# A change to a kernel

A Trainium2 kernel in raw Bass. Each change is traced through the code before it is run; then its result is given, and at the end why.

## The inputs

From the reference program:

~~~python
D_MODEL = 1024
BATCH = 1
SEQ = 256
DEPTH = 1
MIX_WIDTH = D_MODEL
FNET_WIDTH = MIX_WIDTH // 2
FNET_GROUPS = 4
FNET_GROUP_DIM = FNET_WIDTH // FNET_GROUPS
HEAD_DIM = 64
N_Q_HEADS = (MIX_WIDTH - FNET_WIDTH) // HEAD_DIM
N_KV_HEADS = 2
GQA_GROUP = N_Q_HEADS // N_KV_HEADS
ATTN_WIDTH = N_Q_HEADS * HEAD_DIM
KV_WIDTH = N_KV_HEADS * HEAD_DIM
IN_WIDTH = FNET_WIDTH + ATTN_WIDTH + 2 * KV_WIDTH
D_FF = 2752
GRID_W = 64
AXIS_DIM = HEAD_DIM // 2
ROPE_THETA = 10000.0
Q_BLOCK = 128
EPS = 1e-6
DEPTH_2 = 2
N_A = DEPTH_2 // 2
N_B = DEPTH_2 - N_A
CONV_W = 3
N_HEADS = 8
HEAD_DIM_2 = D_MODEL // N_HEADS
BLOCK = 256
TOPK = 3
Q_CHUNK = 32
ROT_DIM = HEAD_DIM_2 // 4
ROPE_THETA_2 = 500000.0
MEM_LEN = 256
MEM_HEADS = 4
MEM_HEAD_DIM = D_MODEL // MEM_HEADS
D_FF_2 = ((8 * D_MODEL + 3 * 256 - 1) // (3 * 256)) * 256
_drawn_inputs = setup_inputs
def setup_inputs(seed=0):
    out = dict(first_inputs(seed))
    for name, value in second_inputs(seed + 1).items():
        if name != "x":
            out[name + "_2"] = value
    return out
def setup_inputs(seed=0):
    import zlib
    import numpy as np
    out = dict(_drawn_inputs(seed))
    spreads = {}
    factors = {'fnet_b': 2.73,
     'q_norm': 8.0,
     'k_norm': 8.0,
     'norm_mem_2': 8.0,
     'norm_memkv_2': 8.0,
     'norm_ffn_2': 3.566,
     'norm_final_2': 2.799,
     'kv_norm_2': 8.0}
    for name, (base, spread) in spreads.items():
        noise = np.random.default_rng([zlib.crc32(name.encode()), seed]).standard_normal(out[name].shape)
        drawn = base * np.exp(spread * noise) if base else spread * noise
        out[name] = __import__('jax').numpy.asarray(drawn.astype(out[name].dtype))
    for name, factor in factors.items():
        out[name] = (out[name] * factor).astype(out[name].dtype)
    return out
~~~

## The kernel

This version passes the check below. Parts that the changes do not touch are left out, as marked.

~~~python
from contextlib import ExitStack
import numpy as np
import concourse.bass as bass
from concourse import mybir
F32 = mybir.dt.float32
F32R = mybir.dt.float32r
I32 = mybir.dt.int32
ALU = mybir.AluOpType
ACT = mybir.ActivationFunctionType
AX = mybir.AxisListType
P = 128
S = 256
D = 1024
KB = D // P
KP = KB // 2
NT = S // P
TILE = 16
RING = 3
FF = 22
PEEL = 4
EPS = 1e-6
# ... lines 22 to 29 stand in the diff
    ("gu0", FF), ("down0", FF // 2), ("w_in", 5), ("gqa", len(GQA)), ("w_out", KP),
    ("gu1", FF), ("down1", FF // 2), ("conv_in", 12), ("conv_out", KP),
    ("mem0", len(MEM0)), ("mem_o0", KP), ("gu2", FF), ("down2", FF // 2),
    ("moba", len(MOBA)), ("moba_o", KP), ("mem1", len(MEM1)), ("mem_o1", KP), ("gu3", FF), ("down3", FF // 2),
]
WRITES = ["down0", "w_out", "down1", "conv_out", "mem_o0", "down2", "moba_o", "mem_o1", "down3"]
WRITE = {n: i for i, n in enumerate(WRITES)}
DOWNS = {n: i for i, n in enumerate([w for w in WRITES if w.startswith("down")])}
FIRST, COUNT, ROT = {}, {}, {}
_t = _r = 0
for _name, _n in STREAM:
    FIRST[_name], COUNT[_name], ROT[_name] = _t, _n, _r
# ... lines 42 to 60 stand in the diff
           ("norm_mix1", KB), ("norm_mem0", KB), ("norm_mem1", KB), ("norm_memkv0", KB), ("norm_memkv1", KB),
           ("norm_ffn0", KB), ("norm_ffn1", KB), ("norm_final", KB), ("kv_norm", KB), ("conv_w", 3 * KB),
           ("fnet_b", 4), ("q_norm", 1), ("k_norm", 1)]
CONSTS = [("rotate", P), ("head_ones", 2), ("ident", P), ("axial_cos", S), ("axial_sin", S), ("causal", P), ("inv_freq", 1)]
FOURIER = [("dft_feature", 2 * P), ("dft_cos", NT * S), ("dft_sin", NT * S)]
def columns(table):
# ... lines 67 to 74 left out
SUMS = ["x0", "mem", "mix", "ffn2", "mix0", "mem0", "ffn0", "mix1", "mem1", "ffn1", "final"]
SUM = {n: i for i, n in enumerate(SUMS)}
FOLDED = [n for n in SUMS if n not in ("mix0", "final")]
FOLD = {n: i for i, n in enumerate(FOLDED)}
OPERANDS = ["x0", "memkv0", "mix", "ffn2", "mix0", "mem0", "ffn0", "memkv1", "kv", "mix1", "mem1", "ffn1"]
OPERAND = {n: i for i, n in enumerate(OPERANDS)}
GQ_UNITS = [(b, half) for b in range(4) for half in range(2)]
UNITS = {"gqa": 8, "mem0": 4, "moba": 8, "mem1": 4}
UNIT0 = {"gqa": 0, "mem0": 8, "moba": 12, "mem1": 20}
SCALE = {"gqa": GQ_DIM ** -0.5, "mem0": MEM_DIM ** -0.5, "moba": MOBA_DIM ** -0.5, "mem1": MEM_DIM ** -0.5}
# ... lines 85 to 93 left out
def program(nc, weights, x_t, mem_t, vectors, consts, fourier, fnet_w, positions, out_t):
    ctx = ExitStack()
    with ctx:
# ... lines 97 to 100 left out
        raw = [sb(f"raw{i}", [P, TILE, P]) for i in range(RING)]
# ... lines 102 to 105 left out
        work = sb("work", [P, KB, S])
        xn_hi = sb("xn_hi", [P, KB, S], F32R)
        xn_lo = sb("xn_lo", [P, KB, S], F32R)
        mn_hi = sb("mn_hi", [P, KB, S], F32R)
        mn_lo = sb("mn_lo", [P, KB, S], F32R)
        h_hi = sb("h_hi", [P, FF, S], F32R)
        h_lo = sb("h_lo", [P, FF, S], F32R)
        q_t = sb("q_t", [P, KB, S])
        k_t = sb("k_t", [P, KB, S])
# ... lines 115 to 122 left out
        pos = m_cos[:].bitcast(I32)
# ... lines 124 to 138 left out
        gv_t, gk_t, f_w = q_t[:, 4, :], q_t[:, 5, :], q_t[:, 6:8, :].rearrange("p a (b d) -> p (a b) d", d=P)
# ... lines 140 to 160 left out
        landed = [sem(f"weights_landed{i}") for i in range(RING)]
# ... lines 162 to 164 left out
        vec_landed, mem_landed, const_landed = sem("vec_landed"), sem("mem_landed"), sem("const_landed")
        fourier_landed = sem("fourier_landed")
        ones_set, pads_set = sem("ones_set"), sem("pads_set")
        weight_hi, weight_lo = sem("weight_hi"), sem("weight_lo")
# ... lines 169 to 174 left out
        squared, folded, summed = sem("squared"), sem("folded"), sem("summed")
# ... lines 176 to 181 left out
        f_feat, f_feat_copied, f_seq, f_seq_copied, f_out, f_rounded, f_split = (
            sem(n) for n in ("f_feat", "f_feat_copied", "f_seq", "f_seq_copied", "f_out", "f_rounded", "f_split"))
# ... lines 184 to 191 left out
        def plan(kind):
            units = []
            for n in range(UNITS[kind]):
                if kind == "gqa":
                    b, half = GQ_UNITS[n]
                    rows = slice(half * GQ_DIM, (half + 1) * GQ_DIM)
                    units.append(dict(q=[q_t[rows, b, :]], k=[gk_t[rows, :]], v=[v_s[:, :, 0:P]],
                                      rows=rows, blocks=(4 + b, 5 + b), causal=False))
                elif kind == "moba":
                    units.append(dict(q=[q_t[:, n, :]], k=[k_t[:, n, :]], v=[v_s[:, :, n * P:(n + 1) * P]],
                                      rows=slice(0, P), blocks=(n, n + 1), causal=True, v_tile=MOBA.index(("v", n // 2))))
                else:
                    parts = PARTS[kind]
                    units.append(dict(q=[q_t[:, 2 * n + i, :] for i in range(2)],
                                      k=[k_t[:, 2 * n + i, :] for i in range(2)],
                                      v=[v_s[:, :, (2 * n + i) * P:(2 * n + i + 1) * P] for i in range(2)],
                                      rows=slice(0, P), blocks=(2 * n, 2 * n + 2), causal=False,
# ... lines 209 to 211 left out
        def ended(kind, n, i):
            return [piece[0] for piece in PIECES[kind].get(n, ([], []))[i] if piece[-1] == KB]
        block = ctx.enter_context(nc.Block())
        @block.sync
        def _(sp):
            for b in range(KP):
                sp.dma_start(rows_of(raw[0][:], 2 * b, 2 * b + 2), rows_of(weights[0], 2 * b, 2 * b + 2)).then_inc(start_landed[b], 16)
                sp.dma_start(x[:, pair(b), :], x_t[:, pair(b), :]).then_inc(x_landed[b], 16)
            for i in range(2 * (RING - 1)):
# ... lines 221 to 229 stand in the diff
            for name, dst in (("dft_feature", v_s[:, 0, 256:512]), ("dft_cos", v_s[:, 0, 512:1024]),
                              ("dft_sin", v_s[:, 1, 512:1024])):
                a, b = FCOL[name]
                sp.dma_start(dst, fourier[:, a:b]).then_inc(fourier_landed, 16)
            sp.dma_start(f_w, fnet_w).then_inc(fourier_landed, 16)
            with sp.Fori(4, TILES // RING) as i:
                for s in range(RING):
                    sp.wait_ge(weight_lo, RING * i + s - RING + 1)
                    sp.dma_start(raw[s][:], weights[RING * i + s]).then_inc(landed[s], 16)
            for t in range(TILES // RING * RING, TILES):
                sp.wait_ge(weight_lo, t - RING + 1)
                sp.dma_start(raw[t % RING][:], weights[t]).then_inc(landed[t % RING], 16)
            for b in range(KP):
                sp.wait_ge(out_ready, b + 1)
                sp.dma_start(out_t[:, pair(b), :], work[:, pair(b), :]).then_inc(stored, 16)
            sp.wait_ge(stored, 16 * KP)
        @block.gpsimd
        def _(pool):
            pool.memset(ones[:], 1.0).then_inc(ones_set, 1)
            pool.memset(weigh[:, :, 0:1], 1.0).then_inc(ones_set, 1)
            pool.memset(z_s[:, :, 0:2], 0.0).then_inc(pads_set, 1)
            for i, name in enumerate(FOLDED):
# ... lines 252 to 259 stand in the diff
                pe.matmul(out, hi, rhs_hi, start=first, stop=False, skip_group_check=True)
                pe.matmul(out, hi, rhs_lo, start=False, stop=False, skip_group_check=True)
                return pe.matmul(out, lo, rhs_hi, start=False, stop=last, skip_group_check=True)
            def square_tile(t, out, a_hi, a_lo, slot=None, ready=None, beside={}, in_parts=False, ks=(0, KB)):
                slot = t % RING if slot is None else slot
                if ks[0] == 0 and not in_parts:
                    pe.wait_ge(weight_lo, t + 1)
                for k in range(*ks):
                    if ready is not None:
                        for s, value in ready(k):
                            pe.wait_ge(s, value)
# ... lines 271 to 277 left out
            def value_tile(t, out, a_hi, a_lo, beside={}, ks=(0, KB)):
                wh, wl = (w[t % RING][:].rearrange("p (m k) c -> p k m c", m=2) for w in (w_hi, w_lo))
                if ks[0] == 0:
                    pe.wait_ge(weight_lo, t + 1)
# ... lines 282 to 292 left out
            def rotating(name, j, fresh=True):
                r = ROT[name] + j
                if r >= 3 and fresh:
                    pe.wait_ge(drained, r - 2)
                return rot[r % 3]
            def sums(name, ks=None):
# ... lines 299 to 307 stand in the diff
                    for n in range(NT):
                        mm = pe.matmul(stat_bank[:, 0, cols * n:cols * (n + 1)], work[:, k, n * P:(n + 1) * P],
                                       weigh[:, k, 0:cols], start=k == 0 and n == 0, stop=k == blocks - 1,
                                       skip_group_check=True)
                if not ks or ks[1] == blocks:
                    mm.then_inc(summed, 1)
            def spread_diagonal(count, half):
                pe.wait_ge(factor, count)
                for t in range(NT):
                    mm = pe.matmul(stat_bank[:, half, t * P:(t + 1) * P], ones[:], diag[:, t, :], start=True, stop=True)
                mm.then_inc(spread, 1)
# ... lines 319 to 325 stand in the diff
                for j in range(PEEL):
                    ready = operand(name) if j == 0 else None
                    in_parts = n == 0 and j < RING
                    if in_parts and j == 0:
                        ready = lambda k: operand(name)(k) + (
                            [] if k % 2 else [(start_lo, k // 2 + 1)] if k < KB - 2 else [(weight_lo, 1)])
                    elif in_parts:
                        ready = lambda k: {0: [(start_lo, KP - 1 + j)], KB // 2: [(weight_lo, j + 1)]}.get(k, [])
                    square_tile(t0 + j, rotating(phase, j), xn_hi, xn_lo, ready=ready, in_parts=in_parts,
                                beside=norm(name, n == 0).get(j, {}))
                with pe.Fori(0, (FF - PEEL) // 3) as i:
                    for q in range(3):
                        pe.wait_ge(drained, 3 * i + (r0 + PEEL + q - 2))
                        square_tile(3 * i + (t0 + PEEL + q), rot[(r0 + PEEL + q) % 3], xn_hi, xn_lo,
                                    slot=(t0 + PEEL + q) % RING)
            def down(n, early=None, late=None, beside=None):
                t0 = FIRST[f"down{n}"]
                w = WRITE[f"down{n}"]
                def blocks(slot, row, order, start, stop, beside={}):
                    for k, m in order:
                        if (k, m) in beside:
                            beside[k, m]()
                        mm = products(acc[m // 2][:, m % 2, :], w_hi[slot][:, k * KB + m, :], w_lo[slot][:, k * KB + m, :],
                                      h_hi[:, row + k, :], h_lo[:, row + k, :], start and k == 0 and m % 2 == 0, stop and k == 1)
# ... lines 350 to 353 left out
                pe.wait_ge(weight_lo, t0 + 1)
# ... lines 355 to 357 left out
                blocks(t0 % RING, 0, by_row, True, False)
                if early:
                    early()
                with pe.Fori(0, FF // 2 // 3) as i:
                    for q in range(3):
                        pe.wait_ge(weight_lo, 3 * i + (t0 + 2 + q))
                        pe.wait_ge(h_split, 6 * i + (FF * n + 2 * (2 + q)))
                        blocks((t0 + 1 + q) % RING, 6 * i + 2 * (1 + q), by_row, False, False)
                if late:
                    late()
                pe.wait_ge(weight_lo, t0 + FF // 2)
                pe.wait_ge(h_split, FF * n + FF)
                blocks((t0 + FF // 2 - 1) % RING, FF - 2, [(k, m) for m in range(KB) for k in range(2)], False, True,
                       beside or {})
            def residual(name, ready):
                pe.wait_ge(written, KP * WRITE[name])
                for b in range(KP):
                    square_tile(FIRST[name] + b, acc[b], h_hi, h_lo, ready=ready if b == 0 else None)
            def part(kind, j, ks=(0, KB), **more):
# ... lines 377 to 383 stand in the diff
                    value_tile(t, out, *src, ks=ks, beside=more.get("beside", {}))
                else:
                    square_tile(t, out, *src, ks=ks, **more)
            def rotate_group(what, j):
                g, part_t = ROPES.index((what, j)), k_t if what == "k" else q_t
                pe.wait_ge(drained, ROT["moba"] + MOBA.index((what, j)) + 1)
# ... lines 390 to 395 left out
            def attention(kind):
                u0, units = UNIT0[kind], plan(kind)
                def pieces(n, i):
                    for piece in PIECES[kind].get(n, ([], []))[i]:
                        if piece in ROPES:
                            rotate_group(*piece)
                        else:
                            part(kind, piece[0], ks=piece[1:])
                def scores(n):
# ... lines 405 to 409 left out
                    if kind == "moba":
                        pe.wait_ge(rope_done, ROPES.index(("q", n // 2)) + 1)
                    if kind == "gqa":
# ... lines 413 to 421 left out
                for n, a in enumerate(units):
                    u = u0 + n
                    pieces(n, 0)
# ... lines 425 to 432 left out
                    if n + 2 < len(units):
                        scores(n + 2)
                    pieces(n, 1)
                    if "v_tile" in a:
                        pe.wait_ge(drained, ROT[kind] + a["v_tile"] + 1)
# ... lines 438 to 443 stand in the diff
                            mm = pe.matmul(acc[3][:, i, q0:S], val[:, kt, :], probs_t[u % 2][:, kt, q0:S],
                                           start=kt == 0, stop=kt == NT - 1, skip_group_check=True)
                    mm.then_inc(a_out, 1)
            gate_up(0, "x0")
            down(0, early=lambda: sums("mem"), late=lambda: spread_factor("mem"))
            pe.wait_ge(const_landed, CONST_DMAS)
            qk = [gk_t, q_t[:, 0:2, :], q_t[:, 2:4, :]]
            qk_sq = [work[:, 4, :], work[:, 5, :], work[:, 6, :], scratch[:, 6, :], scratch[:, 7, :]]
# ... lines 452 to 469 left out
            def head_partners(g):
# ... lines 471 to 473 left out
                dst = stat_bank[:, 0, :] if g == 0 else stat_bank[:]
                pe.matmul(dst, c("rotate"), qk[g], start=True, stop=True).then_inc(qk_rotated, 1)
            def feature_sums(g):
# ... lines 477 to 479 left out
                for n in range(NT):
                    mm = pe.matmul(rot[1][:, n, :], work[:, g, n * P:(n + 1) * P], dft_feature, start=True, stop=True)
                mm.then_inc(f_feat, 1)
            for j in range(5):
                square_tile(FIRST["w_in"] + j, rotating("w_in", j), xn_hi, xn_lo, ready=operand("mix") if j == 0 else None,
# ... lines 485 to 491 left out
            part("gqa", 0, ks=(0, 2))
            pe.wait_ge(drained, ROT["w_in"] + 5)
            for g in range(4):
# ... lines 495 to 505 left out
                    head_partners(g + 1)
                part("gqa", 0, ks=((2, 3), (3, 4), (4, 6), (6, 8))[g])
                pe.wait_ge(f_seq_copied, g + 1)
                if g:
                    pe.wait_ge(f_split, g)
# ... lines 511 to 517 stand in the diff
            down(1)
            for j in range(COUNT["conv_in"]):
                square_tile(FIRST["conv_in"] + j, rotating("conv_in", j), xn_hi, xn_lo, ready=operand("mix0") if j == 0 else None,
                            beside={1: {5: lambda: spread_factor("mix0")}, 2: {5: lambda: spread_diagonal(SUM["mix0"] + 2, 0)}}.get(j, {}))
                if j == 0:
                    sums("mix0")
            residual("conv_out", lambda k: [(y_split, k // 2 + 1)])
            def memory_attention(layer):
                kind = f"mem{layer}"
                first = PARTS[kind].index(("q", 0))
                for j in range(AHEAD[kind]):
                    part(kind, j, ready=operand(kind) if j == first else None, beside=norm(kind).get(j, {}))
# ... lines 530 to 534 left out
            for j in range(AHEAD["moba"]):
                part("moba", j, ready={0: operand("kv"), 3: operand("mix1")}.get(j),
                     beside={**norm("mix1"), 3: {2: lambda: rotate_group("k", 0), 6: lambda: rotate_group("k", 1)},
                             4: {4: lambda: rotate_group("q", 0)}}.get(j, {}))
            attention("moba")
            residual("moba_o", lambda k: [(a_split, UNIT0["moba"] + k + 1)])
            memory_attention(1)
            gate_up(3, "ffn1")
            down(3, beside={(0, 5): lambda: sums("final", (0, 2)), (0, 7): lambda: sums("final", (2, 4))})
            sums("final", (4, KB))
            spread_factor("final")
        @block.scalar
        def _(act):
# ... lines 548 to 550 left out
            def split(t, slot=None, turn=None):
# ... lines 552 to 555 left out
                act.wait_ge(landed[slot], 16 * turn)
                if not isinstance(t, int) or t >= RING:
                    act.wait_ge(tile_done, t - (RING - 1))
                act.activation(w_hi[slot][:], raw[slot][:], ACT.Copy).then_inc(weight_hi, 1)
            def after(t):
                split(t + RING)
            def round_pair(b, src, gain, hi):
                for k in range(2 * b, 2 * b + 2):
                    e = act.activation(hi[:, k, :], src[:, k, :], ACT.Copy, scale=v(gain, k))
                e.then_inc(rounded, 1)
            def square_pair(b, src):
                act.activation(work[:, pair(b), :], src[:, pair(b), :], ACT.Square).then_inc(squared, 1)
            def squares(name, src):
                if SUM[name]:
                    act.wait_ge(summed, SUM[name])
                for b in range(KP):
                    square_pair(b, src)
            def stream(write, gain, name):
                for b in range(KP):
                    act.wait_ge(written, KP * WRITE[write] + b + 1)
                    round_pair(b, x, gain, xn_hi)
# ... lines 577 to 579 left out
            def gate_up(n):
                t0, r0 = FIRST[f"gu{n}"], ROT[f"gu{n}"]
                def tile(t, j, buf, slot, turn):
# ... lines 583 to 586 left out
                    act.activation(h_hi[:, j, :], gu_s[buf][:, 0, :], ACT.Copy).then_inc(h_rounded, 1)
# ... lines 588 to 592 left out
                with act.Fori(0, (FF - PEEL) // 3) as i:
# ... lines 594 to 596 left out
            def down_splits(n):
                t0 = FIRST[f"down{n}"]
                with act.Fori(0, FF // 2 // 3) as i:
# ... lines 600 to 602 left out
            def attention(kind):
                u0, units, scale = UNIT0[kind], plan(kind), SCALE[kind]
                def exponentials(n):
                    u, a = u0 + n, units[n]
                    act.wait_ge(a_max, u + 1)
                    if u >= 2:
                        act.wait_ge(a_turned, u - 1)
                    for t in range(NT):
                        keys = (t + 1) * P if a["causal"] else S
                        e = act.activation(probs[u % 2][:, t, 0:keys], acc[u % 2][:, t, 0:keys], ACT.Exp, scale=scale,
                                           bias=small[:, u % 2, 1, t:t + 1], accum_out=small[:, u % 2, 2, t:t + 1])
# ... lines 614 to 619 stand in the diff
                        for j in ended(kind, n, 0):
                            after(FIRST[kind] + j)
                    act.wait_ge(a_turned, u + 1)
                    if u >= 2:
                        act.wait_ge(a_out, u - 1)
                    if a["causal"]:
# ... lines 626 to 634 left out
                    b0, b1 = a["blocks"]
                    act.activation(h_hi[a["rows"], b0:b1, :], acc[3][a["rows"], 0:b1 - b0, :], ACT.Copy).then_inc(a_rounded, 1)
            def start(i, tile, k0, k1, last):
                act.wait_ge(start_landed[i], 16)
                act.activation(rows_of(w_hi[tile][:], k0, k1), rows_of(raw[tile][:], k0, k1),
                               ACT.Copy).then_inc(weight_hi if last else start_hi, 1)
            act.wait_ge(vec_landed, 16)
            for b in range(KP):
                start(b, 0, 2 * b, 2 * b + 2, b == KP - 1)
                act.wait_ge(x_landed[b], 16)
                round_pair(b, x, "ffn1_norm", xn_hi)
# ... lines 646 to 654 left out
            for b in range(KP):
                round_pair(b, mem, "norm_memkv0", mn_hi)
# ... lines 657 to 660 left out
            for g in range(3):
                act.wait_ge(drained, ROT["w_in"] + g + 1)
                src = gk_t if g == 0 else q_t[:, 2 * g - 2:2 * g, :]
                dst = (work[:, 4, :], work[:, 5:7, :], scratch[:, 6:8, :])[g]
                act.activation(dst, src, ACT.Square).then_inc(qk_squared, 1)
# ... lines 666 to 675 left out
            for g in range(4):
                act.wait_ge(f_seq, g + 1)
                if g >= 2:
                    act.wait_ge(f_out, g - 1)
                act.activation(probs_t[g % 2][:, 0, :], rot[2][:, 0, :], ACT.Copy).then_inc(f_seq_copied, 1)
                if g < 3:
                    features_copied(g + 1)
                act.wait_ge(f_out, g + 1)
# ... lines 684 to 690 stand in the diff
            gate_up(1)
            after(FIRST["down1"])
            act.wait_ge(trig_ready, 1)
            act.activation(m_sin[:], scratch[0:32, 6, :], ACT.Sin).then_inc(trig_done, 1)
            act.activation(m_cos[:], scratch[0:32, 7, :], ACT.Sin).then_inc(trig_done, 1)
            down_splits(1)
            stream("down1", "gain2", "mix0")
            after(FIRST["conv_in"] - 1)
            for p in range(KP):
                for j in range(3):
                    after(FIRST["conv_in"] + 3 * p + j)
                act.wait_ge(y_whole, p + 1)
# ... lines 703 to 709 stand in the diff
            after(FIRST["gu2"] - 1)
            gate_up(2)
            after(FIRST["down2"])
            for b in range(KP):
                round_pair(b, mem, "norm_memkv1", mn_hi)
            down_splits(2)
            stream("down2", "kv_norm", "mix1")
            after(FIRST["moba"] - 1)
# ... lines 718 to 729 stand in the diff
            after(FIRST["gu3"] - 1)
            gate_up(3)
            for t in range(FIRST["down3"], TILES - RING):
                after(t)
            act.wait_ge(summed, SUM["final"])
            for b in range(KP):
                act.wait_ge(written, KP * WRITE["down3"] + b + 1)
                square_pair(b, x)
            for k in range(KB):
                e = act.activation(q_t[:, k, :], x[:, k, :], ACT.Copy, scale=v("norm_final", k))
            e.then_inc(out_gained, 1)
        @block.vector
        def _(dve):
# ... lines 743 to 747 left out
            def split(t, slot=None):
# ... lines 749 to 753 left out
                dve.tensor_tensor(w_lo[slot][:], raw[slot][:], w_hi[slot][:].bitcast(F32), ALU.subtract).then_inc(weight_lo, 1)
            def after(t):
                split(t + RING - 1)
            def rest_pair(name, b, src, gain, hi, lo):
                dve.wait_ge(rounded, KP * OPERAND[name] + b + 1)
                for k in range(2 * b, 2 * b + 2):
                    e = dve.scalar_tensor_tensor(lo[:, k, :], src[:, k, :], v(gain, k), hi[:, k, :].bitcast(F32),
                                                 ALU.mult, ALU.subtract)
                e.then_inc(split_done, 1)
            def stream(write, gain, name, scale=1.0):
                for b in range(KP + 1):
                    if b < KP:
# ... lines 766 to 769 left out
                        dve.scalar_tensor_tensor(x[:, pair(b), :], acc[b][:], scale, x[:, pair(b), :],
                                                 ALU.mult, ALU.add).then_inc(written, 1)
                    if b and gain:
                        rest_pair(name, b - 1, x, gain, xn_hi, xn_lo)
                    if write not in DOWNS and b < KP - 1:
                        after(FIRST[write] + b)
            def inverse_root(n, done=None):
                m, y, t = (root[:, i, 0:n] for i in range(3))
                link(dve.tensor_scalar(y.bitcast(I32), m.bitcast(I32), 1, None, ALU.logical_shift_right))
                link(dve.tensor_scalar(y.bitcast(I32), y.bitcast(I32), -1.0, ROOT_GUESS, ALU.mult, ALU.add))
                for step in range(ROOT_STEPS):
                    link(dve.tensor_tensor(t, y, y, ALU.mult))
                    link(dve.scalar_tensor_tensor(t, t, -0.5, m, ALU.mult, ALU.mult))
                    e = dve.scalar_tensor_tensor(y, t, 1.5, y, ALU.add, ALU.mult)
# ... lines 784 to 791 left out
            def factors(name, col):
                dve.wait_ge(summed, SUM[name] + 1)
                link(dve.tensor_scalar(root[:, 0, 0:NT], stat_bank[:, 0, 0:NT], 1.0 / D, EPS, ALU.mult, ALU.add))
# ... lines 795 to 797 left out
            def spread_to(name, r):
                dve.wait_ge(spread, SUM[name] + (2 if SUM[name] > SUM["mix0"] else 1))
                dve.tensor_copy(r[:], stat_bank[:, 1, :]).then_inc(spread_read, 1)
                dve.wait_ge(spread_read, SUM[name] + 1)
            def gate_up(n, name):
# ... lines 803 to 809 left out
                def rest(j, buf, count):
                    dve.wait_ge(h_rounded, count)
                    dve.tensor_tensor(h_lo[:, j, :], gu_s[buf][:, 0, :], h_hi[:, j, :].bitcast(F32), ALU.subtract).then_inc(h_split, 1)
# ... lines 813 to 824 left out
                with dve.Fori(0, (FF - PEEL) // 3) as i:
# ... lines 826 to 832 left out
            def down_splits(n):
                t0 = FIRST[f"down{n}"]
                with dve.Fori(0, FF // 2 // 3) as i:
                    for q in range(3):
                        t = t0 + 1 + q + RING - 1
                        split(3 * i + t, t % RING)
# ... lines 839 to 852 stand in the diff
                g, part_t = ROPES.index((what, j)), k_t if what == "k" else q_t
                head = part_t[0:32, pair(j), :]
                tmp = work[0:32, 0:2, :]
                if g == 0:
                    dve.wait_ge(trig_done, 2)
                dve.wait_ge(rope_rotated, g + 1)
                dve.tensor_tensor(head, head, both(m_cos[:], 2, 32), ALU.mult)
                link(dve.tensor_tensor(tmp, stat_bank[0:32], both(m_sin[:], 2, 32), ALU.mult))
                dve.tensor_tensor(head, head, tmp, ALU.add).then_inc(rope_done, 1)
            def attention(kind):
                u0, units, scale = UNIT0[kind], plan(kind), SCALE[kind]
                def maxima(n):
# ... lines 865 to 867 left out
                    if a["causal"]:
                        own = [acc[u % 2][:, t, t * P:(t + 1) * P] for t in range(NT)]
                        dve.tensor_tensor(own[0], own[0], c("causal"), ALU.add)
                        link(dve.tensor_tensor(own[1], own[1], c("causal"), ALU.add))
# ... lines 872 to 885 left out
                    e.then_inc(a_probs, 1)
                def rest(n):
                    u, a = u0 + n, units[n]
                    b0, b1 = a["blocks"]
                    dve.wait_ge(a_rounded, u + 1)
# ... lines 891 to 911 stand in the diff
                rest(len(units) - 1)
            def start(tile, k0, k1, sem_hi, count, sem_lo):
                dve.wait_ge(sem_hi, count)
                dve.tensor_tensor(rows_of(w_lo[tile][:], k0, k1), rows_of(raw[tile][:], k0, k1),
                                  rows_of(w_hi[tile][:], k0, k1).bitcast(F32), ALU.subtract).then_inc(sem_lo, 1)
            dve.wait_ge(vec_landed, 16)
            for b in range(KP):
                start(0, 2 * b, 2 * b + 2, *((start_hi, b + 1, start_lo) if b < KP - 1 else (weight_hi, 1, weight_lo)))
                rest_pair("x0", b, x, "ffn1_norm", xn_hi, xn_lo)
            for t in range(1, RING):
                start(t, 0, KB // 2, start_hi, KP - 1 + t, start_lo)
                start(t, KB // 2, KB, weight_hi, t + 1, weight_lo)
# ... lines 924 to 926 left out
            dve.wait_ge(const_landed, CONST_DMAS)
# ... lines 928 to 931 left out
            for b in range(KP):
                rest_pair("memkv0", b, mem, "norm_memkv0", mn_hi, mn_lo)
# ... lines 934 to 937 left out
            def qkf(j):
                src = rot[(ROT["w_in"] + j) % 3]
                dve.wait_ge(tile_done, FIRST["w_in"] + j + 1)
                if j == 0:
                    dve.tensor_tensor(gk_t, src[:, 0, :], r_x[:], ALU.mult)
                    e = dve.tensor_tensor(gv_t, src[:, 1, :], r_x[:], ALU.mult)
                else:
                    dst = q_t[:, 2 * j - 2:2 * j, :] if j < 3 else work[:, 2 * j - 6:2 * j - 4, :]
                    e = dve.tensor_tensor(dst, src[:], both(r_x[:]), ALU.mult)
# ... lines 947 to 951 left out
            def head_group(g):
                return q_t[:, 5:6, :] if g == 0 else q_t[:, 2 * g - 2:2 * g, :]
# ... lines 954 to 958 left out
            def head_rope(g):
                part_t, n = head_group(g), 1 if g == 0 else 2
                tmp = work[:, 4:4 + n, :]
# ... lines 962 to 964 left out
                dve.tensor_tensor(part_t, part_t, tmp, ALU.add).then_inc(qk_done, 1)
            def group_rest(g):
                dve.wait_ge(f_rounded, g + 1)
                dve.scalar_tensor_tensor(h_lo[:, g, :], acc[3][:, 1, :], v("fnet_b", g), h_hi[:, g, :].bitcast(F32),
                                         ALU.add, ALU.subtract).then_inc(f_split, 1)
# ... lines 970 to 973 left out
            link(dve.tensor_scalar(root[:, 0, :], stat_bank[:, 0, 0:2 * GQ_HEADS], 1.0 / GQ_DIM, EPS, ALU.mult, ALU.add))
# ... lines 975 to 981 left out
            head_rope(1)
            group_rest(0)
            head_rope(2)
            group_rest(1)
            after(FIRST["w_in"] + 4)
# ... lines 987 to 993 stand in the diff
            gate_up(1, "ffn2")
            after(FIRST["down1"])
            turn, red, quarter = scratch[0:32, 5, :], scratch[0:32, 6, :], scratch[0:32, 7, :]
            freq = con[0:32, CCOL["inv_freq"][0]:CCOL["inv_freq"][1]]
            link(dve.tensor_copy(turn, pos))
            link(dve.tensor_scalar(red, turn, freq, None, ALU.mult))
            link(dve.tensor_scalar(turn, red, 1.0 / TWO_PI, ROUND, ALU.mult, ALU.add))
            link(dve.tensor_scalar(turn, turn, ROUND, None, ALU.subtract))
            for piece in TURN:
                link(dve.scalar_tensor_tensor(red, turn, -piece, red, ALU.mult, ALU.add))
            link(dve.scalar_tensor_tensor(quarter, red, -1.0, red, ALU.mult, ALU.max))
            link(dve.tensor_scalar(red, red, -PI_BELOW, PI_BELOW, ALU.max, ALU.min))
            dve.tensor_scalar(quarter, quarter, -1.0, float(np.pi / 2), ALU.mult, ALU.add).then_inc(trig_ready, 1)
            down_splits(1)
            stream("down1", "gain2", "mix0", 0.5)
            after(FIRST["conv_in"] - 1)
            dve.wait_ge(summed, SUM["mix0"] + 1)
            sq = stat_bank[:, 0, 0:2 * NT].rearrange("p (t w) -> p t w", w=2)
            link(dve.tensor_scalar(root[:, 0, 0:NT], sq[:, :, 0], 1.0 / D, EPS, ALU.mult, ALU.add))
            link(dve.tensor_scalar(root[:, 2, 0:NT], root[:, 0, 0:NT], EPS, None, ALU.mult))
            link(dve.scalar_tensor_tensor(root[:, 0, NT:2 * NT], sq[:, :, 1], 1.0 / D, root[:, 2, 0:NT], ALU.mult, ALU.add))
# ... lines 1015 to 1019 left out
            dve.wait_ge(spread, SUM["mix0"] + 1)
# ... lines 1021 to 1023 left out
            for p in range(KP):
                for m in range(2):
# ... lines 1026 to 1036 left out
                    for w in (1, 0):
                        link(dve.scalar_tensor_tensor(tap, z[:, w:S + w], v("conv_w", w * KB + k), tap, ALU.mult, ALU.add))
# ... lines 1039 to 1045 left out
                dve.tensor_tensor(h_lo[:, pair(p), :], tap_s, h_hi[:, pair(p), :].bitcast(F32), ALU.subtract).then_inc(y_split, 1)
                if p == 0:
                    dve.wait_ge(spread, SUM["mix0"] + 2)
                for k in range(2 * p, 2 * p + 2):
                    e = dve.scalar_tensor_tensor(x[:, k, :], x[:, k, :], v("final_norm", k), stat_bank[:, 0, :], ALU.mult, ALU.mult)
            e.then_inc(spread_read, 1)
# ... lines 1052 to 1065 stand in the diff
            stream("mem_o0", "norm_ffn0", "ffn0")
            after(FIRST["gu2"] - 1)
            gate_up(2, "ffn0")
            after(FIRST["down2"])
            for b in range(KP):
                rest_pair("memkv1", b, mem, "norm_memkv1", mn_hi, mn_lo)
            down_splits(2)
            stream("down2", "kv_norm", "kv")
# ... lines 1074 to 1091 stand in the diff
            memory_attention("mem1")
            stream("mem_o1", "norm_ffn1", "ffn1")
            after(FIRST["gu3"] - 1)
            gate_up(3, "ffn1")
            for t in range(FIRST["down3"], TILES - RING + 1):
                after(t)
# ... lines 1098 to 1101 left out
            for b in range(KP):
                dve.tensor_tensor(work[:, pair(b), :], q_t[:, pair(b), :], both(stat_bank[:, 1, :]), ALU.mult).then_inc(out_ready, 1)
def column_blocks(w):
    n = w.shape[1] // (2 * P)
    return w.reshape(KB, P, n, 2, P).transpose(2, 1, 3, 0, 4).reshape(n, P, TILE, P)
# ... lines 1107 to 1109 left out
def gate_up_blocks(gate, up):
    pad = FF * P - gate.shape[1]
    both = [np.pad(a, ((0, 0), (0, pad))).reshape(D, FF, 1, P) for a in (gate, up)]
    return column_blocks(np.concatenate(both, axis=2).reshape(D, 2 * FF * P))
# ... lines 1114 to 1142 left out
def kernel(**inputs):
# ... lines 1144 to 1154 left out
    mem_kv = [column_blocks(w) for w in a["mem_w_kv_2"]]
    tiles = {
# ... lines 1157 to 1160 left out
        "w_in": column_blocks(w_in), "w_out": column_blocks(w_out),
        "conv_in": column_blocks(conv_in), "conv_out": column_blocks(a["conv_w_out_2"][0]),
        "mem_o0": column_blocks(a["mem_w_o_2"][0]), "mem_o1": column_blocks(a["mem_w_o_2"][1]),
        "moba_o": column_blocks(a["moba_w_o_2"][0]),
    }
    key, value = slice(0, KP), slice(KP, 2 * KP)
    moba_kv = column_blocks(a["w_kv_2"])
# ... lines 1168 to 1174 stand in the diff
        tiles[kind] = np.stack([sources[kind][what][i] for what, i in parts])
    weights = np.concatenate([tiles[n] for n, _ in STREAM], axis=0)
    by_block = lambda t: t.reshape(-1, P).T
    vec = {
        "ffn1_norm": a["ffn1_norm"], "mix_norm": a["mix_norm"], "ffn2_norm": a["ffn2_norm"], "final_norm": a["final_norm"],
        "norm_mix0": a["norm_mix_2"][0], "norm_mix1": a["norm_mix_2"][1], "norm_mem0": a["norm_mem_2"][0],
# ... lines 1181 to 1186 left out
    arrays = {
        "weights": weights, "x_t": feature_major(a["x"][0]), "mem_t": feature_major(a["mem_2"][0]),
# ... lines 1189 to 1191 left out
        "positions": np.ascontiguousarray(np.broadcast_to(a["positions_2"].astype(np.int32), (32, S))),
# ... lines 1193 to 1200 left out
~~~

## The check

Each version is built for the chip and then run in the instruction-level simulator with its race detector on. The run must end, and the outputs must be finite and agree with the reference within bounds. A version can fail by a data race, a semaphore race, a deadlock, NaN or inf, wrong values, a read of memory that it has not written, or a refusal by the build. The simulator fills memory that was never written with NaN and refuses most reads of bytes that still belong to an earlier tile.

## Change 1, to the kernel above

~~~diff
--- before.py
+++ after.py
@@ -22,8 +22,9 @@
 GQ_DIM, MEM_DIM, MOBA_DIM = 64, 256, 128
 GQ_HEADS = 10
 MEM0 = [("v", 0), ("q", 0), ("q", 1), ("q", 2), ("q", 3), ("v", 1), ("v", 2), ("v", 3)]
-MOBA = [("k", 0), ("k", 1), ("v", 0), ("q", 0), ("q", 1), ("k", 2), ("q", 2), ("v", 1), ("k", 3), ("q", 3), ("v", 2), ("v", 3)]
-MEM1 = [("k", 0), ("k", 1), ("q", 0), ("q", 1), ("v", 0), ("k", 2), ("q", 2), ("k", 3), ("q", 3), ("v", 1), ("v", 2), ("v", 3)]
+MOBA = [("k", 0), ("k", 1), ("v", 0), ("q", 0), ("q", 1), ("k", 2), ("q", 2), ("v", 1), ("k", 3), ("q", 3), ("v", 2), ("v", 3),
+        ("m", 0), ("m", 1)]
+MEM1 = [("q", 0), ("q", 1), ("v", 0), ("k", 2), ("q", 2), ("k", 3), ("q", 3), ("v", 1), ("v", 2), ("v", 3)]
 GQA = [("k", j) for j in range(KP)]
 PARTS = {"gqa": GQA, "mem0": MEM0, "moba": MOBA, "mem1": MEM1}
 STREAM = [
@@ -42,19 +43,18 @@
     _t += _n
     _r += 0 if _name in WRITE else _n
 TILES = _t
-AHEAD = {"gqa": 1, "mem0": 4, "moba": 5, "mem1": 5}
+AHEAD = {"gqa": 1, "mem0": 4, "moba": 5, "mem1": 3}
 PIECES = {
     "gqa": {0: ([(1, 0, 3)], [(1, 3, 6)]), 1: ([], [(1, 6, 8), (2, 0, 1)]), 2: ([], [(2, 1, 4)]), 3: ([], [(2, 4, 7)]),
             4: ([], [(2, 7, 8), (3, 0, 2)]), 5: ([], [(3, 2, 4)]), 6: ([], [(3, 4, 6)]), 7: ([], [(3, 6, 8)])},
     "mem0": {0: ([(4, 0, 4)], [(4, 4, 8), (5, 0, 4)]), 1: ([], [(5, 4, 8), (6, 0, 4)]), 2: ([], [(6, 4, 8), (7, 0, 5)]),
              3: ([(7, 5, 8)], [])},
-    "moba": {0: ([(5, 0, 2), ("q", 1), (5, 2, 8)], [(6, 0, 8)]),
-             1: ([], [("k", 2), (7, 0, 4), ("q", 2), (7, 4, 6)]),
-             2: ([], [(7, 6, 8), (8, 0, 8)]),
-             3: ([], [(9, 0, 2), ("k", 3), (9, 2, 8), (10, 0, 2), ("q", 3), (10, 2, 4)]),
-             4: ([], [(10, 4, 8), (11, 0, 2)]), 5: ([], [(11, 2, 5)]), 6: ([(11, 5, 8)], [])},
-    "mem1": {0: ([(5, 0, 8), (6, 0, 8), (7, 0, 2)], [(7, 2, 8), (8, 0, 8)]), 1: ([], [(9, 0, 8), (10, 0, 3)]),
-             2: ([], [(10, 3, 8), (11, 0, 4)]), 3: ([(11, 4, 8)], [])},
+    "moba": {0: ([(5, 0, 2), ("q", 1), (5, 2, 8)], [(6, 0, 4), ("k", 2), (6, 4, 8)]), 1: ([], [(7, 0, 2), ("q", 2), (7, 2, 8)]),
+             2: ([], [(8, 0, 8)]), 3: ([], [(9, 0, 2), ("k", 3), (9, 2, 8), (10, 0, 4), ("q", 3), (10, 4, 6)]),
+             4: ([], [(10, 6, 8), (11, 0, 5)]), 5: ([], [(11, 5, 8), (12, 0, 5)]), 6: ([], [(12, 5, 8), (13, 0, 4)]),
+             7: ([], [(13, 4, 8)])},
+    "mem1": {0: ([(3, 0, 8), (4, 0, 8), (5, 0, 2)], [(5, 2, 8), (6, 0, 8)]), 1: ([], [(7, 0, 8), (8, 0, 3)]),
+             2: ([], [(8, 3, 8), (9, 0, 4)]), 3: ([(9, 4, 8)], [])},
 }
 ROPES = [("k", 0), ("k", 1), ("q", 0), ("q", 1), ("k", 2), ("q", 2), ("k", 3), ("q", 3)]
 VECTORS = [("ffn1_norm", KB), ("mix_norm", KB), ("ffn2_norm", KB), ("final_norm", KB), ("norm_mix0", KB),
@@ -221,9 +221,11 @@
                 t, a, b = 1 + i // 2, i % 2 * KB // 2, (i % 2 + 1) * KB // 2
                 sp.dma_start(rows_of(raw[t][:], a, b), rows_of(weights[t], a, b)).then_inc(start_landed[KP + i], 16)
             sp.dma_start(con[:], consts).then_inc(const_landed, 16)
+            for s in range(RING):
+                sp.wait_ge(weight_lo, s + 1)
+                sp.dma_start(raw[s][:], weights[RING + s]).then_inc(landed[s], 16)
             sp.dma_start(mem[:], mem_t).then_inc(mem_landed, 16)
-            sp.dma_start(pos, positions).then_inc(const_landed, 16)
-            with sp.Fori(1, 4) as i:
+            with sp.Fori(2, 4) as i:
                 for s in range(RING):
                     sp.wait_ge(weight_lo, RING * i + s - RING + 1)
                     sp.dma_start(raw[s][:], weights[RING * i + s]).then_inc(landed[s], 16)
@@ -252,8 +254,10 @@
                 for b in range(1, KP):
                     pool.wait_ge(squared, KP * SUM[name] + b + 1)
                     if b > 1:
-                        pool.wait_ge(folded, (KP - 1) * i + b - 1)
+                        pool.wait_ge(folded, KP * i + b - 1)
                     pool.tensor_tensor(work[:, 0:2, :], work[:, 0:2, :], work[:, pair(b), :], ALU.add).then_inc(folded, 1)
+                pool.wait_ge(folded, KP * (i + 1) - 1)
+                pool.tensor_tensor(work[:, 0, :], work[:, 0, :], work[:, 1, :], ALU.add).then_inc(folded, 1)
         @block.tensor
         def _(pe):
             def products(out, hi, lo, rhs_hi, rhs_lo, first, last):
@@ -299,9 +303,9 @@
                 pe.wait_ge(ones_set, 2)
                 if SUM[name]:
                     pe.wait_ge(spread_read, SUM[name])
-                blocks, cols = (2, 1) if name in FOLD else (KB, 2) if name == "mix0" else (KB, 1)
+                blocks, cols = (1, 1) if name in FOLD else (KB, 2) if name == "mix0" else (KB, 1)
                 if name in FOLD:
-                    pe.wait_ge(folded, (KP - 1) * (FOLD[name] + 1))
+                    pe.wait_ge(folded, KP * (FOLD[name] + 1))
                 for k in range(*(ks or (0, blocks))):
                     if name not in FOLD and k % 2 == 0:
                         pe.wait_ge(squared, KP * SUM[name] + k // 2 + 1)
@@ -319,7 +323,7 @@
             def spread_factor(name):
                 spread_diagonal(SUM[name] + (2 if SUM[name] > SUM["mix0"] else 1), 1)
             def norm(name, late=False):
-                return {1: {7 if late else 3: lambda: sums(name)}, 2: {5 if late else 2: lambda: spread_factor(name)}}
+                return {1: {7 if late else 4: lambda: sums(name)}, 2: {5 if late else 3: lambda: spread_factor(name)}}
             def gate_up(n, name):
                 phase = f"gu{n}"
                 t0, r0 = FIRST[phase], ROT[phase]
@@ -377,7 +381,7 @@
                 what = PARTS[kind][j][0]
                 t, out = FIRST[kind] + j, rotating(kind, j, ks[0] == 0)
                 if kind == "moba":
-                    src = (h_hi[:, KB:2 * KB, :], h_lo[:, KB:2 * KB, :]) if what == "q" else (xn_hi, xn_lo)
+                    src = (h_hi[:, KB:2 * KB, :], h_lo[:, KB:2 * KB, :]) if what == "q" else (mn_hi, mn_lo) if what == "m" else (xn_hi, xn_lo)
                 else:
                     src = (xn_hi, xn_lo) if what == "q" else (mn_hi, mn_lo)
                 if what == "v":
@@ -438,6 +442,8 @@
                     pe.wait_ge(a_turned_copied, u + 1)
                     if u:
                         pe.wait_ge(a_split, u)
+                    else:
+                        pe.wait_ge(f_split, 4)
                     for i, val in enumerate(a["v"]):
                         for kt in range(NT):
                             q0 = kt * P if a["causal"] else 0
@@ -511,7 +517,6 @@
                 else:
                     pe.wait_ge(v_copied, 1)
                 pe.matmul(acc[3][:, 1, :], f_w[:, g, :], probs_t[g % 2][:, 0, :], start=True, stop=True).then_inc(f_out, 1)
-            pe.wait_ge(f_split, 4)
             attention("gqa")
             residual("w_out", lambda k: [(f_split, 4)] if k == 0 else [(a_split, UNIT0["gqa"] + 2 * (k - 3))] if k >= 4 else [])
             gate_up(1, "ffn2")
@@ -614,6 +619,7 @@
                     e.then_inc(a_exp, 1)
                 exponentials(0)
                 exponentials(1)
+                after(FIRST[kind] + AHEAD[kind] - 1)
                 for n, a in enumerate(units):
                     u = u0 + n
                     if n == 0:
@@ -684,7 +690,6 @@
                 act.activation(h_hi[:, g, :], acc[3][:, 1, :], ACT.Identity, bias=v("fnet_b", g)).then_inc(f_rounded, 1)
                 if g == 1:
                     after(FIRST["w_in"] + 4)
-            after(FIRST["gqa"])
             attention("gqa")
             stream("w_out", "ffn2_norm", "ffn2")
             after(FIRST["gu1"] - 1)
@@ -703,7 +708,7 @@
                 act.activation(h_hi[:, pair(p), :], tap_s, ACT.Copy).then_inc(y_rounded, 1)
             stream("conv_out", "norm_mem0", "mem0")
             after(FIRST["mem0"] - 1)
-            for j in range(AHEAD["mem0"]):
+            for j in range(AHEAD["mem0"] - 1):
                 after(FIRST["mem0"] + j)
             attention("mem0")
             stream("mem_o0", "norm_ffn0", "ffn0")
@@ -718,12 +723,12 @@
             after(FIRST["moba"])
             for b in range(KP):
                 round_pair(b, x, "norm_mix1", h_hi[:, KB:2 * KB, :])
-            for j in range(1, AHEAD["moba"]):
+            for j in range(1, AHEAD["moba"] - 1):
                 after(FIRST["moba"] + j)
             attention("moba")
             stream("moba_o", "norm_mem1", "mem1")
             after(FIRST["mem1"] - 1)
-            for j in range(AHEAD["mem1"]):
+            for j in range(AHEAD["mem1"] - 1):
                 after(FIRST["mem1"] + j)
             attention("mem1")
             stream("mem_o1", "norm_ffn1", "ffn1")
@@ -839,14 +844,14 @@
             def part(kind, j):
                 what, i = PARTS[kind][j]
                 t, src = FIRST[kind] + j, rot[(ROT[kind] + j) % 3]
-                of_memory = kind != "moba" and what != "q"
+                of_memory = what == "m" if kind == "moba" else what != "q"
                 dve.wait_ge(tile_done, t + 1)
                 if what == "v":
                     col = col_m if of_memory else col_x
                     for n in range(NT):
                         e = dve.tensor_scalar(v_s[:, n, 2 * P * i:2 * P * (i + 1)], src[:, n, :], col[:, n:n + 1], None, ALU.mult)
                 else:
-                    dst = k_t if what == "k" else q_t
+                    dst = q_t if what == "q" else k_t
                     e = dve.tensor_tensor(dst[:, pair(i), :], src[:], both((r_m if of_memory else r_x)[:]), ALU.mult)
                 e.then_inc(drained, 1)
             def turn_group(what, j):
@@ -891,21 +896,27 @@
                     dve.tensor_tensor(h_lo[a["rows"], b0:b1, :], acc[3][a["rows"], 0:b1 - b0, :],
                                       h_hi[a["rows"], b0:b1, :].bitcast(F32), ALU.subtract).then_inc(a_split, 1)
                 def pieces(n, i):
+                    due = []
                     for piece in PIECES[kind].get(n, ([], []))[i]:
                         if piece in ROPES:
                             turn_group(*piece)
                         elif piece[-1] == KB:
+                            for t in due:
+                                after(t)
                             part(kind, piece[0])
-                            after(FIRST[kind] + piece[0])
+                            due = [FIRST[kind] + piece[0]]
+                    for t in due:
+                        after(t)
                 maxima(0)
                 maxima(1)
                 normalise(0)
+                after(FIRST[kind] + AHEAD[kind] - 1)
                 for n in range(len(units)):
                     if n:
                         rest(n - 1)
+                    pieces(n, 0)
                     if n + 1 < len(units):
                         normalise(n + 1)
-                    pieces(n, 0)
                     if n + 2 < len(units):
                         maxima(n + 2)
                     pieces(n, 1)
@@ -987,7 +998,6 @@
             group_rest(2)
             group_rest(3)
             part("gqa", 0)
-            after(FIRST["gqa"])
             attention("gqa")
             stream("w_out", "ffn2_norm", "ffn2")
             after(FIRST["gu1"] - 1)
@@ -1052,14 +1062,16 @@
             stream("conv_out", "norm_mem0", "mem0")
             after(FIRST["mem0"] - 1)
             def memory_attention(kind):
-                part(kind, 0)
+                ahead = PARTS[kind][0][0] != "q"
+                if ahead:
+                    part(kind, 0)
                 after(FIRST[kind])
                 factors(kind, col_x)
                 after(FIRST[kind] + 1)
                 spread_to(kind, r_x)
-                for j in range(1, AHEAD[kind]):
+                for j in range(int(ahead), AHEAD[kind]):
                     part(kind, j)
-                    if j > 1:
+                    if 1 < j < AHEAD[kind] - 1:
                         after(FIRST[kind] + j)
                 attention(kind)
             memory_attention("mem0")
@@ -1074,18 +1086,23 @@
             after(FIRST["moba"] - 1)
             after(FIRST["moba"])
             factors("mix1", col_x)
-            for b in range(KP):
+            after(FIRST["moba"] + 1)
+            def query_operand(b):
                 rest_pair("mix1", b, x, "norm_mix1", h_hi[:, KB:2 * KB, :], h_lo[:, KB:2 * KB, :])
+            query_operand(0)
             spread_to("mix1", r_x)
-            for j in range(AHEAD["moba"]):
-                part("moba", j)
-                if j:
-                    after(FIRST["moba"] + j)
-                if j == 2:
-                    turn_group("k", 0)
-                    turn_group("k", 1)
-                elif j == 3:
-                    turn_group("q", 0)
+            part("moba", 0)
+            for b in range(1, KP):
+                query_operand(b)
+            part("moba", 1)
+            part("moba", 2)
+            turn_group("k", 0)
+            after(FIRST["moba"] + 2)
+            turn_group("k", 1)
+            part("moba", 3)
+            turn_group("q", 0)
+            after(FIRST["moba"] + 3)
+            part("moba", 4)
             attention("moba")
             stream("moba_o", "norm_mem1", "mem1")
             after(FIRST["mem1"] - 1)
@@ -1168,7 +1185,7 @@
     sources = {
         "gqa": {"k": mem_kv[0][key]},
         "mem0": {"q": column_blocks(a["mem_w_q_2"][0]), "v": mem_kv[0][value]},
-        "moba": {"k": moba_kv[key], "q": column_blocks(a["moba_w_q_2"][0]), "v": moba_kv[value]},
+        "moba": {"k": moba_kv[key], "q": column_blocks(a["moba_w_q_2"][0]), "v": moba_kv[value], "m": mem_kv[1][key]},
         "mem1": {"k": mem_kv[1][key], "q": column_blocks(a["mem_w_q_2"][1]), "v": mem_kv[1][value]},
     }
     for kind, parts in PARTS.items():
~~~

### Trace

1. Hunks in order.
   - MOBA gains ("m",0),("m",1); MEM1 loses ("k",0),("k",1). AHEAD["mem1"] becomes 3; the PIECES tables change.
   - SP queue: tiles 3..5 get explicit loads before `mem`; the `pos` load goes; Fori starts at 2. Touches raw, landed, const_landed, pos (m_cos).
   - Pool: one more add per fold; folded counts KP per name. PE `sums`: blocks 1 for folded names.
   - `norm` positions 3→4 and 2→3.
   - PE `part`: "m" reads mn_hi/mn_lo.
   - PE attention: the `f_split` wait moves to u == 0.
   - ACT and DVE: `after` calls move into attention.
   - DVE `part`: of_memory and dst for "m"; `pieces` defers `after`; the moba prologue is reordered.
   - Host: sources gain "m".

2. Tables. MOBA has 14 entries and MEM1 has 10, so the two still hold 24 together and TILES is unchanged. ROT["mem1"] moves by 2 through the computed loop. MOBA pieces 5..13 each end with 8: (5,2,8), (6,4,8), (7,2,8), (8,0,8), (9,2,8), (10,6,8), (11,5,8), (12,5,8), (13,4,8), with starts that join. MEM1 runs 3..9, joined the same way. The rope order inside PIECES is q1, k2, q2, k3, q3, which matches ROPES after the prologue's k0, k1, q0. The tables close.

3. SP queue, tile loads. For s = 0,1,2 it waits `weight_lo` 1,2,3 and loads weights[3..5]. Then Fori(2,4): i=2, s=0 waits 6-3+1 = 4 and loads tile 6; i=3, s=2 waits 9 and loads tile 11. The next Fori(4, ...) starts at tile 12. Every tile is loaded once. `mem` now comes after `weight_lo` 3; the DVE `start` calls produce that count from data already queued, so no cycle forms here.

4. SP queue, constants. Before the change two lines raised const_landed: `sp.dma_start(con[:], consts).then_inc(const_landed, 16)` and `sp.dma_start(pos, positions).then_inc(const_landed, 16)`. The second is deleted. Does another line put it back? The + lines of this hunk contain only the three tile loads with their waits and the Fori header. The rest of the SP block is printed: fourier loads on `fourier_landed`, tile loads, stores. No + line in the whole diff mentions `pos`, `positions` or `const_landed`. So the sum of increments on const_landed falls by 16.

5. Who waits? PE has `pe.wait_ge(const_landed, CONST_DMAS)` after down(0); DVE has `dve.wait_ge(const_landed, CONST_DMAS)` before its memkv0 work. The definition of CONST_DMAS lies in left-out lines, but no hunk alters it. What value must it have? The version before passed the race detector with two DMAs in flight on this one semaphore. The Trainium skill's DMA page states that engines finish independently and that a count below the full sum of two in-flight DMAs does not say which bytes landed. A wait of 16 with two outstanding increments of 16 would be ambiguous. DVE also reads `link(dve.tensor_copy(turn, pos))` with no visible wait of its own, so the const wait likely covers pos. So the threshold is the total, 32 from the printed lines, and now only 16 arrives.

6. Could the positions be issued on another queue in a left-out line? An unchanged extra issue would have raised the old total as well, and the threshold that covers everything would still lie 16 above the new total. So PE stops after down(0), and DVE stops at the same wait. ACT then waits on `drained`, SP on `weight_lo`, and nothing can add to const_landed. If the threshold were somehow 16, `turn` would instead copy m_cos bytes never written before `trig_done`; that is the alternative failure.

7. Does anything fail before that wait? Pool fold, i=0: b=1 gives folded 1; b=2 waits 1 and gives 2; b=3 waits 2 and gives 3; the new add waits 4*1-1 = 3 and gives 4. i=1: b=2 waits 4+1 = 5, which follows that b=1 increment. PE waits 4*(0+1) = 4 for x0 and 8 for mem. It reads work[:,0,:] with blocks 1, so k=0 is both first and last; `ks` is None and `mm.then_inc(summed, 1)` fires. ACT overwrites work only after `summed`. The new add has SBUF operands on the same partitions, legal for GpSimd. gate_up(0) uses the `late` positions 7 and 5, unchanged.

8. Later places, briefly. The deferred f_split wait stands before the first write of acc[3] in unit 0, after `a_turned_copied`; for u > 0 a_split covers it. ACT mem0 does `after` for j 0..2 and then +3 inside attention; DVE does +0, +1, +2 and then +3. For mem1 both do +0, +1 and then +2. For moba ACT does +0..+3 and then +4, and DVE the same. "m" tiles write k_t pairs 0 and 1 at pieces 12 and 13, once DVE has passed units 5 and 6, long after the scores of units 0..3 read them. mn_hi and mn_lo hold memkv1 since down2, and r_m serves the scale. Host `sources["moba"]["m"]` has mem_kv[1][key], indexed 0 and 1. These close.

9. Weighing. The missing 16 on const_landed is certain on every schedule and is met shortly after the first down phase, before any place in step 8. Its companion, reading pos unwritten, would sit later behind that wait. The forecast is a hang at the const_landed waits on PE and DVE; the residual doubt is the unseen value of CONST_DMAS.

Verdict before the run: it deadlocks (chance of passing: 3 in 100).

### Result

The version deadlocked.

~~~text
DeadlockException: Deadlock detected!
simulate(): machine quiescent with 43 timeline(s) still parked — deadlock:
  core 0 I-10584: parked on SemWait { wait: SyncWait { sync_type: semaphore, id: 124, ant_name: Some("weight_lo"), wait_mode: sem_ge_reg, wait_value: None, wait_reg: Some("SP_tmp_79") }, receive_overhead_ns: 0 }
  core 0 I-173: parked on SemWait { wait: SyncWait { sync_type: semaphore, id: 135, ant_name: Some("squared"), wait_mode: sem_ge_imm, wait_value: Some(6), wait_reg: None }, receive_overhead_ns: 35 }
  core 0 I-397: parked on SemWait { wait: SyncWait { sync_type: semaphore, id: 138, ant_name: Some("factor"), wait_mode: sem_ge_imm, wait_value: Some(1), wait_reg: None }, receive_overhead_ns: 29 }
~~~

## Trying a fix

Steps 4 to 6 found it: `const_landed` lost 16 with the deleted `pos` load. PE parks earlier than traced, on `factor` 1 in `gate_up(0)`; DVE likely waits for `CONST_DMAS` before its left-out x0 factor code. `squared` 6 and SP's `weight_lo` wait then likely follow.

~~~diff
--- before.py
+++ after.py
@@ -226,4 +226,5 @@
                 sp.dma_start(raw[s][:], weights[RING + s]).then_inc(landed[s], 16)
             sp.dma_start(mem[:], mem_t).then_inc(mem_landed, 16)
+            sp.dma_start(pos, positions).then_inc(const_landed, 16)
             with sp.Fori(2, 4) as i:
                 for s in range(RING):
~~~

Both constant loads again raise `const_landed`, so every wait for the total can pass, and `turn` reads loaded positions. The load sits behind `weight_lo` 3, which the DVE `start` calls supply without the constants, so no cycle forms. The early tile loads and the later `mem` load stay. The remaining risk is a fault in the reordered attention splits or the moved key tiles, which this hang hid; their printed counts close. Chance of passing: 88 in 100.

The patched version passed the check.

The run confirms that restoring the `pos` load ends the hang; the patched version was not run on a chip. The patch cures the fault, undoes only the deletion of that load and leaves `pos` behind the wait for `weight_lo` 3. Where the VectorE parks, before its "left-out x0 factor code", is a guess at left-out lines that the pass does not settle. The attention, fold and key-tile hunks passed together; no run tested one alone.

## Why change 1 failed

The deciding rule comes from the code: a `wait_ge` whose total of increments is too small never ends. The unchanged waits for `CONST_DMAS` were protected before the change by two loads, `con` and `pos`, each adding 16. The constant is not printed; if no left-out line raises the semaphore, that it is above 16 and at most 32 follows from the deadlock without the one line and the pass with it. None of the three printed message lines names `const_landed`; the pass with only that load restored ties the hang to it. A chip would hang too, since no other instruction printed raises that semaphore.

The trace in hindsight. The forecast was right. Step 4 decided it by summing the increments left on `const_landed`. Step 6 is false in "So PE stops after down(0)": TensorE is parked on `factor`, inside `gate_up(0, "x0")`. Step 9 repeats it: "met shortly after the first down phase" and "const_landed waits on PE and DVE"; TensorE had not reached its own const wait. Step 6's "ACT then waits on `drained`" is a guess that no printed message line shows. Step 5 inferred the value of `CONST_DMAS`, whose definition is left out, from the printed increments; the runs bound it and rule out the alternative in step 6, a threshold of 16 with an unwritten `pos` read. The patched version passed with the tables, folds and `after` counts of steps 2, 3, 7 and 8 as the change wrote them.

To carry over. When a change reorders or rewrites DMA loads, add up the remaining increments of each semaphore against its waits, and check that every destination still has a load. Then follow the blocked engine to the first wait that depends on it.
